# A change to a kernel

A Trainium2 kernel in raw Bass. Each change is traced through the code before it is run; then its result is given, and at the end why.

## The inputs

From the reference program:

~~~python
D_MODEL = 1024
BATCH = 1
SEQ = 1024
DEPTH = 1
N_MEM = 256
DN_HEADS = 4
DN_HEAD_DIM = 128
DN_CONV = 4
DN_CHUNK = 64
SA_HEADS = 4
SA_HEAD_DIM = 64
SA_KV_RANK = 128
IDX_HEADS = 8
IDX_DIM = 64
IDX_TOPK_MAX = 256
QBLOCK = 128
MEM_HEADS = 4
MEM_HEAD_DIM = 64
DN_WIDTH = DN_HEADS * DN_HEAD_DIM
SA_WIDTH = SA_HEADS * SA_HEAD_DIM
MEM_WIDTH = MEM_HEADS * MEM_HEAD_DIM
MIX_WIDTH = DN_WIDTH + SA_WIDTH + MEM_WIDTH
IN_SPLITS = (
    DN_WIDTH, DN_WIDTH, DN_WIDTH, DN_WIDTH, DN_HEADS, DN_HEADS,
    SA_WIDTH, SA_KV_RANK, SA_WIDTH, IDX_HEADS * IDX_DIM, IDX_DIM, IDX_HEADS,
    MEM_WIDTH, MEM_WIDTH,
)
IN_WIDTH = sum(IN_SPLITS)
DEEPNORM_ALPHA = (2.0 * DEPTH) ** 0.25
DEEPNORM_BETA = (8.0 * DEPTH) ** -0.25
LN_EPS = 1e-5
RMS_EPS = 1e-6
kernel_name = 'hybrid_deltanet_dsa_memory_deepnorm'
_drawn_inputs = setup_inputs
def setup_inputs(seed: int = 0) -> dict:
    key = jax.random.key(seed)
    ks = jax.random.split(key, 14)
    nrm = jax.random.normal
    x = nrm(ks[0], (BATCH, SEQ, D_MODEL), jnp.float32)
    mem = nrm(ks[1], (BATCH, N_MEM, D_MODEL), jnp.float32)
    w_in = nrm(ks[2], (DEPTH, D_MODEL, IN_WIDTH), jnp.float32) * D_MODEL ** -0.5
    v0 = 2 * DN_WIDTH
    w_in = w_in.at[:, :, v0:v0 + DN_WIDTH].multiply(DEEPNORM_BETA)
    conv_w = nrm(ks[3], (DEPTH, DN_CONV, 3 * DN_WIDTH), jnp.float32) * DN_CONV ** -0.5
    dn_a_log = jnp.log(jax.random.uniform(ks[4], (DEPTH, DN_HEADS), jnp.float32, 1.0, 16.0))
    dt = jnp.exp(jax.random.uniform(ks[5], (DEPTH, DN_HEADS), jnp.float32,
                                    float(np.log(1e-3)), float(np.log(1e-1))))
    dn_dt_bias = dt + jnp.log(-jnp.expm1(-dt))
    dn_norm_w = 1.0 + 0.02 * nrm(ks[6], (DEPTH, DN_HEAD_DIM), jnp.float32)
    kv_norm_w = 1.0 + 0.02 * nrm(ks[7], (DEPTH, SA_KV_RANK), jnp.float32)
    w_uk = nrm(ks[8], (DEPTH, SA_HEADS, SA_KV_RANK, SA_HEAD_DIM), jnp.float32) * SA_KV_RANK ** -0.5
    w_uv = nrm(ks[9], (DEPTH, SA_HEADS, SA_KV_RANK, SA_HEAD_DIM), jnp.float32) * (SA_KV_RANK ** -0.5 * DEEPNORM_BETA)
    w_mem_kv = nrm(ks[10], (DEPTH, D_MODEL, 2 * MEM_WIDTH), jnp.float32) * D_MODEL ** -0.5
    w_mem_kv = w_mem_kv.at[:, :, MEM_WIDTH:].multiply(DEEPNORM_BETA)
    w_out = nrm(ks[11], (DEPTH, MIX_WIDTH, D_MODEL), jnp.float32) * (MIX_WIDTH ** -0.5 * DEEPNORM_BETA)
    ln_g = 1.0 + 0.02 * nrm(ks[12], (DEPTH, D_MODEL), jnp.float32)
    ln_b = 0.02 * nrm(ks[13], (DEPTH, D_MODEL), jnp.float32)
    return {'x': x, 'mem': mem, 'w_in': w_in, 'conv_w': conv_w, 'dn_a_log': dn_a_log,
            'dn_dt_bias': dn_dt_bias, 'dn_norm_w': dn_norm_w, 'kv_norm_w': kv_norm_w,
            'w_uk': w_uk, 'w_uv': w_uv, 'w_mem_kv': w_mem_kv, 'w_out': w_out,
            'ln_g': ln_g, 'ln_b': ln_b}
def setup_inputs(seed=0):
    import zlib
    import numpy as np
    out = dict(_drawn_inputs(seed))
    spreads = {}
    factors = {'mem': 6.608,
     'dn_a_log': 2.915,
     'dn_norm_w': 59.472,
     'kv_norm_w': 26.665,
     'w_uk': 2.796,
     'w_mem_kv': 5.886,
     'ln_g': 8.359,
     'ln_b': 7.939}
    for name, (base, spread) in spreads.items():
        noise = np.random.default_rng([zlib.crc32(name.encode()), seed]).standard_normal(out[name].shape)
        drawn = base * np.exp(spread * noise) if base else spread * noise
        out[name] = __import__('jax').numpy.asarray(drawn.astype(out[name].dtype))
    for name, factor in factors.items():
        out[name] = (out[name] * factor).astype(out[name].dtype)
    return out
~~~

## The kernel

This version passes the check below. Parts that the changes do not touch are left out, as marked.

~~~python
from contextlib import ExitStack
import numpy as np
import concourse.bass as bass
from concourse import mybir
P = 128
SEQ, DM = 1024, 1024
NB = SEQ // P
KT = DM // P
NMEM = 256
DNH, DND = 4, 128
SAH, SAD, RANK = 4, 64, 128
IXH, IXD = 8, 64
# ... lines 13 to 27 left out
NLEV = 7
# ... lines 29 to 35 left out
STAGED_MEM = ("kmT", "vm")
N_SLOTS = 3
BLOCK_ORDER = (3, 4, 2, 5, 1, 6, 0, 7)
SELECT_ORDER = (3, 4, 2, 5, 6, 7)
PLACE = {b: n for n, b in enumerate(BLOCK_ORDER)}
XS_W = SAH * (SEQ + P)
MIXT_AT = 10240
Q_HI_AT, Q_FIRST_AT, QM_FIRST_AT = 6656, 512, 1024
# ... lines 44 to 50 left out
C_ID, C_TRI, C_NEG, C_CAUS, C_ONE, C_LEV, C_KT = 0, 128, 256, 384, 512, 640, 640 + (NLEV - LEV0) * 128
C_BIT = C_KT + SEQ
C_ALL = C_BIT + 32
def shape_constants():
# ... lines 55 to 61 left out
    for i in range(LEV0, NLEV):
        s = 1 << i
        at = C_LEV + (i - LEV0) * P
# ... lines 65 to 68 left out
def idx_chunks(b):
    w = (b + 1) * P
    return [(0, w)] if w <= 512 else [(0, w // 2), (w // 2, w)]
# ... lines 72 to 74 left out
N_SIDE_AHEAD = 16
N_LAST_FILLED = 5
SELECT_RATE = 0.82
def make_plan():
    plan = []
    add = plan.append
# ... lines 81 to 87 left out
    def select(n=1):
        done = 0
        while selection and done < n and not due:
            group = selection.pop(0)
# ... lines 92 to 116 left out
    add(("split", "k0"))
# ... lines 118 to 121 left out
    add(("ckvT", 1))
    add(("cTok", 0))
    add(("cTok", 1))
# ... lines 125 to 135 stand in the diff
    index_tiles = [("idx", b, j, c) for b in range(2, NB) for c in range(len(idx_chunks(b))) for j in range(IXH)]
    for i, e in enumerate(index_tiles):
        add(e)
# ... lines 139 to 145 left out
    first_block = BLOCK_ORDER[0]
    def woven(steps, todo):
        whole, at, n_units = sum(s for s in steps if not isinstance(s, tuple)), 0, len(todo)
        for s in steps:
            if isinstance(s, tuple):
                add(s)
                continue
            at += s
            owed[0] += SELECT_RATE
            update()
            while todo and n_units - len(todo) < n_units * at / whole:
                for e in todo.pop(0):
                    add(e)
                    silus[0] += e[0] == "silu"
            if silus[0] == 0:
                owed[0] -= select(int(owed[0] >= 1))
            silus[0] = 0
        assert not todo
    def scores(b, h):
        return [("sc", b, h, c) for c in range(len(idx_chunks(b)))]
    def pair(kind, h, *rest):
        return [(kind, h, a, *rest) for a in range(2)]
# ... lines 168 to 178 stand in the diff
        after = h + 1
        steps = [*pair("At", h), *pair("tok", h, 0), ("diag_load", h), 1, 1, *pair("tok", h, 2), 1, 1]
        for s in range(LEV0, NLEV):
            steps += [*pair("M", h, s), 1.5, 1.5]
            if not more and s < NLEV - 1:
                steps += [("cT", s - LEV0)]
            if s == NLEV - 1 and more:
# ... lines 186 to 193 stand in the diff
        for b in range(NB):
            if more:
# ... lines 196 to 202 stand in the diff
                steps += [("scanV", h, b), *scores(first_block, n), ("scanS", h, b), *(scores(first_block, 3) if b == NB - 1 else [])]
        if more:
            work, side = head(after, side[:16]), side[16:]
        else:
            work, side = side, []
        woven(steps, work)
    add(("finals",))
    def attention(b):
        units = [[("pT", b, k)] for k in range(b + 1)] + [[("mpT", b, i)] for i in range(2)]
        units[0].append(("rinv", b))
        for k in range(b + 1):
# ... lines 214 to 220 stand in the diff
        placed = sorted(((i + off) / (len(q) + off), qi, i) for qi, (off, q) in enumerate(queues) for i in range(len(q)))
        return [queues[qi][1][i] for _, qi, i in placed]
# ... lines 223 to 226 left out
    for e in [("msc", first_block, 0), ("msc", first_block, 1), ("deltanet_scale", first_block)]:
        add(e)
    for n, b in enumerate(BLOCK_ORDER):
        queues = [(0, attention(b))]
        if n:
            before = output(BLOCK_ORDER[n - 1])
            before[2].append(("deltanet_scale", b))
            queues.append((1, before))
        if n > 1:
            for e in normalise(BLOCK_ORDER[n - 2]):
# ... lines 237 to 243 stand in the diff
            for e in unit:
                add(e)
# ... lines 246 to 255 stand in the diff
    assert all(plan.index(("silu", h, 1)) < plan.index(("tok", h, 0, 1)) for h in range(DNH))
    return with_splits(plan)
def group_of(e):
# ... lines 259 to 261 left out
    if k == "proj":
# ... lines 263 to 268 left out
def with_splits(plan):
    groups = group_order(plan)
    steps, seen, done = [], set(), {e[1] for e in plan if e[0] == "split"}
    for e in plan:
        g = group_of(e)
        if g and g not in seen:
            seen.add(g)
            for ahead in groups[len(seen):len(seen) + 1]:
                if ahead not in done and ahead not in ("mk", "mv"):
                    steps.append(("split", ahead))
                    done.add(ahead)
        steps.append(e)
    return steps
# ... lines 282 to 288 stand in the diff
        return [("P", ("proj", *e[1:4]))] if e[4] == 0 else []
    if k == "side":
# ... lines 291 to 296 stand in the diff
        return [("D", ("S", e[1], e[2]))] * (e[2] < NB - 1) + [("D", ("O", e[1], e[2]))]
    if k == "tok":
        return [("L" if e[3] == 1 else "D", e)]
    return [(POOL_OF[k], e)] if k in POOL_OF else []
def group_columns():
    side = [OFF["qs"], OFF["qs"] + P, OFF["qm"], OFF["qm"] + P, *[OFF["za"] + i * P for i in range(4)],
            OFF["zs"], OFF["zs"] + P, OFF["zm"], OFF["zm"] + P]
    table = {"ki": [(OFF["ki"], IXD), (OFF["ba"], 2 * DNH), (OFF["wi"], IXH)], "ckv": [(OFF["ckv"], P)]}
    for i in range(4):
        table[f"qi{i}"] = [(OFF["qi"] + P * i, P)]
        for part in "qkv":
            table[f"{part}{i}"] = [(OFF[part + "a"] + P * i, P)]
    for i, at in enumerate(side):
# ... lines 310 to 313 left out
def build(nc, x, x_t, mem_t, w_groups, conv_t, dn_a_log, dn_dt_bias, dn_norm_w, kv_norm_w, wuk_r, w_uv, wmem_t, wout_t,
# ... lines 315 to 317 left out
    with ctx:
        def sb(name, cols):
            return ctx.enter_context(nc.sbuf_tensor(name, [P, cols], F32))
        def sb_r(name, cols):
            return ctx.enter_context(nc.sbuf_tensor(name, [P, cols], F32R))
        def sem(name):
            return ctx.enter_context(nc.semaphore(name))
        cst = sb("cst", C_ALL)
        base = nc.sbuf_base
# ... lines 327 to 344 left out
        kmT = over("kmT", 2 * KT * (DM + P) + 8 * P + SEQ, 2 * NMEM)
        vm = over("vm", 2 * KT * (DM + P) + 8 * P + SEQ + 2 * NMEM, 2 * NMEM)
        mix_hi = over("mix_hi", 2 * KT * (DM + P) + 8 * P + SEQ + 4 * NMEM, DM, F32R)
# ... lines 348 to 363 stand in the diff
        wuk = sb("wuk", SAH * SAD)
        wuv = sb("wuv", SAH * SAD)
        cw = sb("cw", 48)
        rows = sb("rows", 128 + 1 + 8)
        sc32 = sb("sc32", 16 * 32)
        hsc = sb("hsc", 16 + 16 + 6 * 8)
        dn_s = sb("dn_s", 2 * 128)
        vnew = sb("vnew", 2 * 128)
# ... lines 372 to 381 left out
        wout = wout_[:, :].rearrange("p (k n) -> p k n", k=KT)
        wout_lo = wout_lo_[:, :].rearrange("p (k n) -> p k n", k=KT)
        wout_hi = wout_hi_[:, :].rearrange("p (k n) -> p k n", k=KT)
# ... lines 385 to 407 left out
        def part_all(h, part):
            return q_odd if part == 0 and h % 2 else qkv[:, part, :].rearrange("p (a c) -> p a c", a=2)
# ... lines 410 to 423 left out
        def av(at, n):
            return arena[:, at:at + n]
        def xs_of(b):
            at = 0 if PLACE[b] % 2 else XS_W - SAH * (b + 1) * P
            return av(at, SAH * (b + 1) * P).rearrange("p (h n) -> p h n", h=SAH)
        pTb = [av(XS_W + i * 512, 512) for i in range(3)]
        latT = av(6144, 512)
# ... lines 431 to 436 stand in the diff
            return av(QM_FIRST_AT, 256).rearrange("p (m t) -> p m t", m=2) if n == 0 else qmTv[:, 1 - n % 2]
        mp = av(7168, 1024)
        mpT = [av(8192 + i * 512, 512) for i in range(2)]
        mix = av(9216, 1024)
        mixT = [av(MIXT_AT + i * 512, 512) for i in range(2)]
# ... lines 442 to 453 left out
        mxp, nmx = misc[:, 20:28], misc[:, 28:32]
        sums, rinv = misc[:, 32:40], misc[:, 40:48]
# ... lines 456 to 471 stand in the diff
        def vacated(key):
            return released_sem[bank_of[key]], use_of[key] - 1
        def first(key):
            return use_of[key] == 1
        def filled(key):
            return filled_sem[bank_of[key]], use_of[key]
        def released(key):
            return released_sem[bank_of[key]], use_of[key]
        def fill_of(key):
            return filled_sem[bank_of[key]]
        def release_of(key):
            return released_sem[bank_of[key]]
# ... lines 484 to 491 left out
        conv_done = sem("conv_done")
# ... lines 493 to 502 left out
        keys_scaled = sem("keys_scaled")
# ... lines 504 to 524 left out
        weights_hi_ready = sem("weights_hi_ready")
        weights_split = sem("weights_split")
        mix_hi_ready = sem("mix_hi_ready")
        mix_split = sem("mix_split")
# ... lines 529 to 531 left out
        order = {}
# ... lines 533 to 549 left out
            load_need[g] = total[i % N_SLOTS]
        side_stored = sem("side_results_stored")
        queries_back = [sem(f"queries_loaded{i}") for i in range(3)]
# ... lines 553 to 559 stand in the diff
        side_mem_back = sem("memory_keys_loaded")
        gates_back = [sem(f"gates_loaded{i}") for i in range(2)]
        staged = [e for e in plan if e[0] in STAGED_MEM or e[0] == "side" and e[3] == 3]
        staged_at = {e: i for i, e in enumerate(staged)}
# ... lines 564 to 576 left out
        def queries_loaded(n):
            return queries_back[query_buffer(n)], 32 * (1 if n == 0 else (n + 1) // 2)
        def mem_queries_loaded(n):
            return mem_queries_back[query_buffer(n)], 16 * (1 if n == 0 else (n + 1) // 2)
        def raw(name):
            at, n = 2048 * (place_of[name] % N_SLOTS), 256 if name in ("mk", "mv") else P
            return ring[:, at:at + KT * n].rearrange("p (k n) -> p k n", k=KT)
        def w_lo(name):
            at = 2048 * (place_of[name] % N_SLOTS)
            return ring_r[:, at:at + 1024].rearrange("p (k n) -> p k n", k=KT)
        def w_hi(name):
            at = 2048 * (place_of[name] % N_SLOTS) + 1024
            return ring_r[:, at:at + 1024].rearrange("p (k n) -> p k n", k=KT)
        def out_piece(view, name):
            j = int(name[3:])
            return view[:, 2 * (j % 4):2 * (j % 4) + 2, 512 * (j // 4):512 * (j // 4) + 512]
        block = ctx.enter_context(nc.Block())
        @block.sync
        def _(sp):
# ... lines 596 to 696 left out
            for i in range(2):
                half = slice(i * 512, (i + 1) * 512)
# ... lines 699 to 730 left out
        def _(pe):
            def group(dst, pairs):
                for i, (w, r) in enumerate(pairs):
                    last = nc.tensor.matmul(dst, w, r, start=(i == 0), stop=(i == len(pairs) - 1))
                return last
# ... lines 736 to 745 left out
            for e in plan:
# ... lines 747 to 837 left out
                elif k == "proj":
                    h, part, t, s = e[1:]
# ... lines 840 to 848 left out
                elif k == "tok":
                    h, a, part = e[1:]
# ... lines 851 to 935 left out
                elif k == "scanS":
# ... lines 937 to 941 left out
                    if b < NB - 1:
                        if not first(ks):
                            pe.wait_ge(*vacated(ks))
                        nc.tensor.matmul(ps(ks)[:, 0:P], blk(row(a, R_KD[h % 2]), i), vn, start=True, stop=True).then_inc(fill_of(ks), 1)
                    if not first(ko):
                        pe.wait_ge(*vacated(ko))
                    if b:
                        nc.tensor.matmul(ps(ko)[:, 0:P], part_block(h, 0, b), dn_s[:, (b % 2) * P:(b % 2 + 1) * P], start=True, stop=True)
                    nc.tensor.matmul(ps(ko)[:, P:2 * P], blk(row(a, R_ATT), i), vn, start=True, stop=True).then_inc(fill_of(ko), 1)
                elif k == "sc":
                    b, h, c = e[1:]
                    if (h, c) == (0, 0):
                        pe.wait_ge(head_queries_split, PLACE[b] + 1)
                        if PLACE[b] == 0:
                            for m in range(2):
                                for t in range(2):
                                    pe.wait_ge(*released(("kh", m, t)))
                    lo, hi = idx_chunks(b)[c]
# ... lines 960 to 966 stand in the diff
                        if PLACE[b] == 0:
                            pe.wait_ge(side_mem_back, 32)
                        pe.wait_ge(*mem_queries_loaded(PLACE[b]))
                    if not first(e):
                        pe.wait_ge(*vacated(e))
                    p0 = 64 * i
                    for m in range(2):
                        last = nc.tensor.matmul(ps(e)[:, m * 256:(m + 1) * 256], q_mem(PLACE[b])[p0:p0 + 64, m, :],
                                                kmT[p0:p0 + 64, m * 256:(m + 1) * 256], start=True, stop=True)
                    last.then_inc(fill_of(e), 1)
                elif k == "pT":
                    b, kt = e[1:]
                    if kt == 0:
                        pe.wait_ge(exps_ready, SAH * (PLACE[b] + 1))
                    if not first(e):
                        pe.wait_ge(*vacated(e))
                    for h in range(SAH):
                        last = tp(ps(e)[:, h * P:(h + 1) * P], xs_of(b)[:, h, kt * P:(kt + 1) * P])
                    last.then_inc(fill_of(e), 1)
# ... lines 986 to 995 left out
                elif k == "mpT":
# ... lines 997 to 1003 left out
                    last.then_inc(fill_of(e), 1)
                elif k == "o":
                    b = e[1]
                    pe.wait_ge(*released(("lat", b)))
                    if not first(e):
                        pe.wait_ge(*vacated(e))
                    for h in range(SAH):
                        nc.tensor.matmul(ps(e)[:, h * 64:(h + 1) * 64], latT[:, h * P:(h + 1) * P], wuv[:, h * 64:(h + 1) * 64], start=True, stop=True)
                    pe.wait_ge(*released(("mpT", b, 0)))
                    pe.wait_ge(*released(("mpT", b, 1)))
# ... lines 1014 to 1016 left out
                    last.then_inc(fill_of(e), 1)
                elif k == "mixT":
                    b, i = e[1:]
                    if i == 0:
                        pe.wait_ge(deltanet_scaled, PLACE[b] + 1)
                    else:
                        pe.wait_ge(*released(("o", b)))
                    if not first(e):
                        pe.wait_ge(*vacated(e))
                    for c in range(4):
# ... lines 1027 to 1045 stand in the diff
            dve_chain = ctx.enter_context(nc.semaphore("dve_chain"))
            steps = [0]
            def link(ins):
                steps[0] += 1
                ins.then_inc(dve_chain, 1)
                dve.wait_ge(dve_chain, steps[0])
# ... lines 1052 to 1055 left out
            def quad(ap):
                return ap.rearrange("p (b t) -> p b t", b=4)
            def scaled_by_decay(e, h, a, to):
# ... lines 1059 to 1064 stand in the diff
                if b == 0:
                    if h:
                        dve.wait_ge(o_stored, 16 * h)
# ... lines 1068 to 1080 left out
            for e in plan:
                k = e[0]
                if k == "x":
# ... lines 1084 to 1097 stand in the diff
                elif k == "cTok":
                    dve.wait_ge(*filled(e))
                    v.tensor_copy(sm[:, 4 * e[1]:4 * e[1] + 4, 0:P], quad(ps(e)[:, :])).then_inc(release_of(e), 1)
# ... lines 1101 to 1103 left out
                elif k == "kiT":
                    cols = slice(e[1] * 512, (e[1] + 1) * 512)
                    dve.wait_ge(key_hi_ready, order[e])
# ... lines 1107 to 1109 left out
                elif k == "qiT":
                    m, t = e[1:]
                    dve.wait_ge(query_hi_ready, order[e])
                    for odd in range(2):
                        hi = q2[0:64, 2 * m + odd, t * 512:(t + 1) * 512].bitcast(F32)
# ... lines 1115 to 1121 left out
                elif k == "idx":
                    b, j, c = e[1:]
                    lo, hi = idx_chunks(b)[c]
                    r = rbuf[(order[e] - 1) % 3]
                    at = score_at(b)
# ... lines 1127 to 1202 left out
                elif k == "gate_sums":
# ... lines 1204 to 1208 left out
                    v.tensor_tensor(s_dG, s_Gt, s_G, ALU.subtract).then_inc(gate_steps_by_dve, 1)
# ... lines 1210 to 1212 left out
                elif k == "kh":
                    m, t = e[1:]
                    dve.wait_ge(head_keys_hi_ready, order[e])
                    for odd in range(2):
                        h = 2 * m + odd
                        keys = keys_of(h)[:, t * 512:(t + 1) * 512]
# ... lines 1219 to 1228 stand in the diff
                    if (h, part, t) == (0, 1, 0):
# ... lines 1230 to 1244 stand in the diff
                        dve.wait_ge(scores_summed, seen["idx"])
                        dve.wait_ge(gate_steps_by_act, 2)
# ... lines 1247 to 1249 left out
                elif k == "KB":
# ... lines 1251 to 1258 left out
                    v.tensor_tensor(quad(row(a, R_KB)), quad(ps(key)[:, :]), bc(f_kb[:, qs_], P), ALU.mult).then_inc(keys_scaled, 1)
# ... lines 1260 to 1263 left out
                elif k == "tok" and e[3] == 2:
                    h, a, part = e[1:]
# ... lines 1266 to 1338 left out
                elif k == "sc":
                    b, h, c = e[1:]
                    lo, hi = idx_chunks(b)[c]
# ... lines 1342 to 1363 left out
                elif k == "rinv":
                    b = e[1]
                    dve.wait_ge(exps_ready, SAH * (PLACE[b] + 1))
                    dve.wait_ge(*released(("msc", b, 0)))
                    dve.wait_ge(*released(("msc", b, 1)))
                    if PLACE[b]:
                        dve.wait_ge(*released(("o", BLOCK_ORDER[PLACE[b] - 1])))
# ... lines 1371 to 1376 left out
                elif k == "mix_split":
                    b = e[1]
                    dve.wait_ge(mix_hi_ready, PLACE[b] + 1)
                    v.tensor_tensor(mix_lo[:, :], av(MIXT_AT, DM), mix_hi[:, :].bitcast(F32), ALU.subtract).then_inc(mix_split, 1)
                elif k == "mixT":
                    b, i = e[1:]
                    dve.wait_ge(*filled(e))
                    dve.wait_ge(gates_back[PLACE[b] % 2], 16 * (PLACE[b] // 2 + 1))
                    gate = zgT[:, PLACE[b] % 2, 4 * i:4 * i + 4, :]
                    if i == 0:
# ... lines 1387 to 1394 stand in the diff
                            dve.wait_ge(st_sem, 16 * PLACE[b])
                    dve.wait_ge(*filled(e))
# ... lines 1397 to 1402 left out
                elif k == "ln":
                    b = e[1]
                    dve.wait_ge(ln_rstd_refined, PLACE[b] + 1)
                    v.tensor_scalar(yres, yres, mv[:, 0:1], rstd, ALU.subtract, ALU.mult).then_inc(ln_scaled, 1)
# ... lines 1407 to 1412 left out
        def _(act):
            sc = nc.scalar
            act_chain = ctx.enter_context(nc.semaphore("act_chain"))
            steps = [0]
            def link(ins):
                steps[0] += 1
                ins.then_inc(act_chain, 1)
                act.wait_ge(act_chain, steps[0])
            def copy(dst, src, scale=1.0):
                return sc.activation(dst, src, ACT.Copy, scale=scale)
# ... lines 1423 to 1435 left out
            for e in plan:
# ... lines 1437 to 1477 left out
                elif k == "idx":
                    b, j, c = e[1:]
                    lo, hi = idx_chunks(b)[c]
# ... lines 1481 to 1495 left out
                elif k == "gates":
# ... lines 1497 to 1505 left out
                    sc.activation(crs, crs, ACT.Exp, scale=-0.5).then_inc(gate_steps_by_act, 1)
                elif k == "gate_sums":
# ... lines 1508 to 1510 left out
                    sc.activation(s_gl, s_Gt, ACT.Exp).then_inc(gate_steps_by_act, 1)
                elif k == "cT" and e[1] == 0:
                    act.wait_ge(*filled(e))
                    copy(c_half[0], ps(e)[:, :]).then_inc(release_of(e), 1)
                elif k == "kh":
                    m, t = e[1:]
                    act.wait_ge(*filled(e))
                    if m == 1:
                        act.wait_ge(conv_done, 6 * DNH)
                    for odd in range(2):
# ... lines 1521 to 1533 stand in the diff
                    n = h * 3 + (1, 0, 2).index(part)
                    act.wait_ge(*filled(key))
                    if n and t == 0:
                        act.wait_ge(conv_done, 2 * n)
                    copy(hbuf[:, 3 + t * 512:3 + (t + 1) * 512], ps(key)[:, :]).then_inc(release_of(key), 1)
                elif k == "silu":
                    h, part = e[1:]
                    n = h * 3 + (1, 0, 2).index(part)
                    act.wait_ge(conv_done, 2 * n + 2)
                    sc.activation(part_all(h, part), part_all(h, part), ACT.Silu).then_inc(silu_done, 1)
                elif k == "tok" and e[3] == 1:
# ... lines 1545 to 1548 left out
                    sc.activation(row(a, R_KD[h % 2]), ps(e)[:, :], ACT.Square).then_inc(k_squares_ready, 1)
                elif k == "tok" and e[3] == 0:
                    h, a = e[1:3]
                    act.wait_ge(*filled(e))
                    sc.activation(row(a, R_QSQ), ps(e)[:, :], ACT.Square).then_inc(release_of(e), 1)
# ... lines 1554 to 1584 left out
                        copy(o_head[:, b, :], ps(("O", h, b))[:, 0:P], s_eG[:, h * NB + b:h * NB + b + 1]).then_inc(state_outputs_ready, 1)
# ... lines 1586 to 1630 left out
        def _(pool):
            g = nc.gpsimd
            pool_chain = ctx.enter_context(nc.semaphore("pool_chain"))
            steps = [0]
            def link(ins):
                steps[0] += 1
                ins.then_inc(pool_chain, 1)
                pool.wait_ge(pool_chain, steps[0])
# ... lines 1639 to 1654 left out
            for e in plan:
# ... lines 1656 to 1679 left out
                elif k == "base":
# ... lines 1681 to 1687 left out
                    for i in range(BASE - 1):
                        m, n = BASE - 1 - i, i + 1
                        part = step_tmp[:, 0:m * n].rearrange("p (r c) -> p r c", c=n)
# ... lines 1691 to 1694 left out
                elif k == "finals":
                    pool.wait_ge(query_norms_ready, 1)
                    link(g.tensor_tensor(s_tmp, s_f, s_f, ALU.mult))
                    pool.wait_ge(output_squares_ready, DNH * NB)
# ... lines 1699 to 1703 left out
                    link(g.tensor_tensor(s_orn, s_orn, s_f, ALU.mult))
                elif k == "rstd":
                    b = e[1]
# ... lines 1707 to 1712 stand in the diff
                    m = mix[:, 0:512].rearrange("p (h d) -> p h d", h=4)
                    g.tensor_tensor(m, m, s_orn[:, 4 * b:4 * b + 4].unsqueeze(2).broadcast_to([P, 4, P]), ALU.mult).then_inc(deltanet_scaled, 1)
                elif k == "ln" and e[1] != BLOCK_ORDER[-1]:
                    b = e[1]
                    pool.wait_ge(ln_scaled, PLACE[b] + 1)
                    if PLACE[b] == 0:
# ... lines 1719 to 1721 left out
def kernel(**inputs):
# ... lines 1723 to 1730 left out
    for name, pieces in group_columns().items():
        at = 0
# ... lines 1733 to 1749 left out
    for name, a in laid.items():
        a = _np.ascontiguousarray(a)
        arrays[f"in_{name}"] = a
        args.append(nc.dram_tensor(f"in_{name}", a.shape, _mybir.dt.from_np(a.dtype), kind="ExternalInput").ap())
    for name, shape in (("side_q", (4, P, SEQ)), ("side_z", (KT, P, SEQ)), ("side_mem", (2, P, 2 * NMEM)), ("side_o", (NB, P, DNW)),
                        *((f"diag_{n}", (LANES * DIAG_ROW,)) for n in "uxy")):
        args.append(nc.dram_tensor(name, shape, _mybir.dt.float32, kind="Internal").ap())
    args.append(nc.dram_tensor("out_y", (1, SEQ, DM), _mybir.dt.float32, kind="ExternalOutput").ap())
# ... lines 1758 to 1760 left out
~~~

## The check

Each version is built for the chip and then run in the instruction-level simulator with its race detector on. The run must end, and the outputs must be finite and agree with the reference within bounds. A version can fail by a data race, a semaphore race, a deadlock, NaN or inf, wrong values, a read of memory that it has not written, or a refusal by the build. The simulator fills memory that was never written with NaN and refuses most reads of bytes that still belong to an earlier tile.

## Change 1, to the kernel above

~~~diff
--- before.py
+++ after.py
@@ -125,11 +125,16 @@
     def part_of(h, part, second=(), fourth=()):
         units = [[("proj", h, part, t, s)] for t in range(2) for s in range(4)]
         units[1] = [*second, *units[1]]
-        units[3] = [*fourth, *units[3], ("conv", h, part, 0)]
-        units[7] = [*units[7], ("conv", h, part, 1)]
+        units[3] = [*fourth, *units[3]]
+        if part < 2:
+            units[3].append(("conv", h, part, 0))
+            units[7].append(("conv", h, part, 1))
         return units
+    def value_part(h, rest):
+        taps = [("tap", h, t, j) for t in range(2) for j in range(4)]
+        return [*part_of(h, 2), *[[*u, tap] for u, tap in zip(rest, taps)], [("silu", h, 2)], *rest[len(taps):]]
     def head(h, rest):
-        return [*part_of(h, 1), *part_of(h, 0, [("silu", h, 1)]), [("silu", h, 0)], *part_of(h, 2), *rest[:1], [("silu", h, 2)], *rest[1:]]
+        return [*part_of(h, 1), *part_of(h, 0, [("silu", h, 1)]), [("silu", h, 0)], *value_part(h, rest)]
     side = [[("side", g, t, s)] for g in range(N_SIDE) for t in range(2) for s in range(4)]
     first_work = [*part_of(0, 1), [("kmT",)], [("gates",)], *part_of(0, 0, [("silu", 0, 1)]), [("vm",)], [("gate_sums",)]]
     n_units = len(first_work)
@@ -168,11 +173,11 @@
     def keys_in(h):
         return [*pair("tok", h, 1), ("ksum", h)]
     def keys_scaled(h):
-        return [*pair("GB", h), *pair("KB", h)]
+        return [*pair("GB", h), ("KB", h, 0)], [("KB", h, 1)]
     def product(h):
         return [*pair("U", h), ("diag_out", h)]
-    ahead = [*keys_in(0), 1, ("knorm", 0), 1, *keys_scaled(0), 1, 1, *pair("KBT", 0), 1, 1, *product(0), *[1] * 6, ("base", 0), *[1] * 6, ("diag_back", 0), 2]
-    woven(ahead, [[("silu", 0, 0)], *part_of(0, 2), *side[:1], [("silu", 0, 2)], *side[1:N_SIDE_AHEAD]])
+    ahead = [*keys_in(0), 1, ("knorm", 0), 1, *sum(keys_scaled(0), []), 1, 1, *pair("KBT", 0), 1, 1, *product(0), *[1] * 6, ("base", 0), *[1] * 6, ("diag_back", 0), 2]
+    woven(ahead, [[("silu", 0, 0)], *value_part(0, side[:N_SIDE_AHEAD])])
     side = side[N_SIDE_AHEAD:]
     for h in range(DNH):
         more = h + 1 < DNH
@@ -186,8 +191,9 @@
                 steps += [("knorm", after)]
             steps += pair("XY", h, s)
             if s == NLEV - 1 and more:
-                steps += keys_scaled(after)
-            steps += [1.5, 1.5]
+                steps += [*keys_scaled(after)[0], 1.5, *keys_scaled(after)[1], 1.5]
+            else:
+                steps += [1.5, 1.5]
             if s == NLEV - 2 and more:
                 steps += keys_in(after)
         steps += [*pair("nw", h), 1]
@@ -196,7 +202,7 @@
                 steps += {1: pair("KBT", after), 2: product(after), 4: [("base", after)], 6: [("diag_back", after)]}.get(b, [])
             if more or b < N_LAST_FILLED:
                 if not more:
-                    steps += [[("q_first",)], [("kh", 0, 0)], [("kh", 0, 1)], [("kh", 1, 0)], [("kh", 1, 1), ("qsplit", first_block)]][b]
+                    steps += [[("q_first",)], [("kh", 0, 0)], [("kh", 0, 1)], [("kh", 1, 0)], [("kh", 1, 1), ("qsplit", first_block), ("qsplit", BLOCK_ORDER[1])]][b]
                 steps += [("scanV", h, b), 1.2, ("scanS", h, b), 1]
             else:
                 n = b - N_LAST_FILLED
@@ -214,7 +220,9 @@
             units[k + 2].append(("lat", b, k))
         return units
     def output(b):
-        return [[("mixT", b, 0), ("mixT", b, 1)], [("mix_split", b)], [], [("y", b, 0)]]
+        return [[("mixT", b, 0), ("mixT", b, 1)], [("mix_split", b)], [], *[[("y", b, 0, s)] for s in range(4)]]
+    def second_half(b):
+        return [("y", b, 1, s) for s in range(4)]
     def normalise(b):
         return [("rstd", b), ("ln", b)]
     def merged(*queues):
@@ -237,7 +245,7 @@
                 add(e)
         if n + 1 < NB:
             nb = BLOCK_ORDER[n + 1]
-            queues.append((0.5, [[("qsplit", nb)], scores(nb, 0), *[scores(nb, h) for h in range(1, SAH)]]))
+            queues.append((0.5, [scores(nb, h) for h in range(SAH)]))
         if n < 2:
             queues.append((2, [[("split", f"out{i}")] for i in range(4 * n, 4 * n + 4)]))
         for unit in merged(*queues):
@@ -246,10 +254,12 @@
         if n + 1 < NB:
             add(("msc", nb, 0))
             add(("msc", nb, 1))
-        if n:
-            add(("y", BLOCK_ORDER[n - 1], 1))
-        add(("o", b))
-    for e in [*normalise(BLOCK_ORDER[-2]), *sum(output(BLOCK_ORDER[-1]), []), ("y", BLOCK_ORDER[-1], 1), *normalise(BLOCK_ORDER[-1])]:
+        if n + 2 < NB:
+            add(("qsplit", BLOCK_ORDER[n + 2]))
+        last = second_half(BLOCK_ORDER[n - 1]) if n else []
+        for e in [*last[:3], ("o", b), *last[3:]]:
+            add(e)
+    for e in [*normalise(BLOCK_ORDER[-2]), *sum(output(BLOCK_ORDER[-1]), []), *second_half(BLOCK_ORDER[-1]), *normalise(BLOCK_ORDER[-1])]:
         add(e)
     assert plan.index(("At", DNH - 1, 1)) < plan.index(("reach", 7))
     assert all(plan.index(("At", h - 1, 1)) < plan.index(("conv", h, 1, 0)) for h in range(1, DNH))
@@ -282,7 +292,7 @@
 POOL_OF = {"kiT": "P", "qiT": "P", "ckvT": "P", "smallT": "P", "cTok": "P", "idx": "D", "gate_sums": "P",
            "kmT": "P", "vm": "P", "cT": "P", "kh": "P", "GB": "D",
            "KBT": "L", "U": "L", "At": "D", "M": "D", "XY": "D", "nw": "D", "sc": "L",
-           "msc": "D", "mixT": "D", "y": "L", "pT": "D", "lat": "P", "mpT": "D", "o": "P"}
+           "msc": "A", "mixT": "A", "pT": "A", "mpT": "A", "lat": "O", "o": "O"}
 def tiles_of(e):
     k = e[0]
     if k == "proj":
@@ -291,6 +301,8 @@
         return [("P", e[:3])] if e[3] == 0 else []
     if k == "lat":
         return [("P", ("lat", e[1]))] if e[2] == 0 else []
+    if k == "y":
+        return [("Y", e[:3])] if e[3] == 0 else []
     if k == "scanV":
         return [("D", ("V", e[1], e[2]))]
     if k == "scanS":
@@ -348,16 +360,17 @@
         score = sb("score", SCORE_W)
         small = sb("small", NB * 144)
         qkvT = sb("qkvT", 3 * SEQ)
+        q_hi_odd = nc.alloc_sbuf_tensor_at("q_hi_odd_blocks", [P, 4 * P], F32R, offset=nc.sbuf_base)
+        stage = sb("stage", 512)
         kst_last = nc.alloc_sbuf_tensor_at("key_stack_last", [P, SEQ], F32R, offset=nc.sbuf_base)
         hbuf = sb("hbuf", 3 + SEQ)
-        stage = sb("stage", 512)
         at_ = nc.sbuf_base
         q2_ = nc.alloc_sbuf_tensor_at("q2", [P, IXH * SEQ], F32R, offset=at_)
         khi_ = nc.alloc_sbuf_tensor_at("khi", [P, SEQ], F32R, offset=at_ + 4 * IXH * SEQ)
         klo_ = nc.alloc_sbuf_tensor_at("klo", [P, SEQ], F32R, offset=at_ + 4 * (IXH + 1) * SEQ)
         o_head_ = sb("o_head", SEQ)
         kst_ = sb_r("key_stack", 3 * SEQ)
-        q_hi = nc.alloc_sbuf_tensor_at("q_hi", [P, 4 * P], F32R, offset=nc.sbuf_base + 4 * Q_HI_AT)
+        q_hi_even = nc.alloc_sbuf_tensor_at("q_hi_even_blocks", [P, 4 * P], F32R, offset=nc.sbuf_base + 4 * Q_HI_AT)
         q_first_lo = nc.alloc_sbuf_tensor_at("q_first_lo", [P, 4 * P], F32R, offset=nc.sbuf_base + 4 * Q_FIRST_AT)
         mix_lo = nc.alloc_sbuf_tensor_at("mix_lo", [P, DM], F32R, offset=nc.sbuf_base + 4 * MIXT_AT)
         arena = sb("arena", 24 * 512)
@@ -431,6 +444,8 @@
         c_half = [row(t, R_KD[0]) for t in range(2)]
         def q_raw(n):
             return av(Q_FIRST_AT, 512) if n == 0 else (q_odd_ if n % 2 else q_even_)[:, :]
+        def q_hi(n):
+            return (q_hi_odd if n % 2 else q_hi_even)[:, :]
         def q_lo(n):
             return (q_first_lo if n == 0 else q_odd_lo if n % 2 else q_even_lo)[:, :]
         def q_mem(n):
@@ -456,16 +471,17 @@
         mmx = misc[:, 48:52]
         bst, mv, rstd, ealog = hsc[:, 0:12], hsc[:, 12:14], hsc[:, 14:15], misc[:, 52:56]
         ss_k, ln_k, rs_k, f_kb, f_kd = (hsc[:, 16 + 8 * i:24 + 8 * i] for i in range(5))
-        pools = {"P": (0, 1), "L": (2, 3), "D": (4, 5, 6, 7)}
+        pools = {"P": (0, 1), "L": (2, 3), "D": (4, 5, 6, 7), "A": (4, 5, 6), "O": (0,), "Y": (1, 7)}
         banks = [ctx.enter_context(nc.psum_tensor(f"bank{i}", [P, 512], F32)) for i in range(8)]
         filled_sem = [sem(f"filled{i}") for i in range(8)]
         released_sem = [sem(f"released{i}") for i in range(8)]
-        bank_of, use_of, count = {}, {}, {k: 0 for k in pools}
+        bank_of, use_of, count, uses = {}, {}, {k: 0 for k in pools}, [0] * 8
         for e in plan:
             for pool, key in tiles_of(e):
                 n = count[pool]
                 bank_of[key] = pools[pool][n % len(pools[pool])]
-                use_of[key] = n // len(pools[pool]) + 1
+                uses[bank_of[key]] += 1
+                use_of[key] = uses[bank_of[key]]
                 count[pool] += 1
         def ps(key):
             return banks[bank_of[key]]
@@ -553,7 +569,6 @@
         mem_queries_back = [sem(f"mem_queries_loaded{i}") for i in range(3)]
         latent_weights_loaded = sem("latent_weights_loaded")
         head_keys_hi_ready = sem("head_keys_hi_ready")
-        head_queries_hi_ready = sem("head_queries_hi_ready")
         head_queries_split = sem("head_queries_split")
         o_stored = sem("head_outputs_stored")
         o_back = sem("head_outputs_loaded")
@@ -960,7 +975,7 @@
                     if not first(e):
                         pe.wait_ge(*vacated(e))
                     keys = keys_of(h)[:, lo:hi]
-                    group(ps(e)[:, 0:hi - lo], [(q_hi[:, h * P:(h + 1) * P], keys), (q_lo(PLACE[b])[:, h * P:(h + 1) * P], keys)]).then_inc(fill_of(e), 1)
+                    group(ps(e)[:, 0:hi - lo], [(q_hi(PLACE[b])[:, h * P:(h + 1) * P], keys), (q_lo(PLACE[b])[:, h * P:(h + 1) * P], keys)]).then_inc(fill_of(e), 1)
                 elif k == "msc":
                     b, i = e[1:]
                     if i == 0:
@@ -1027,19 +1042,23 @@
                         last = tp(ps(e)[:, c * P:(c + 1) * P], mix[:, (4 * i + c) * P:(4 * i + c + 1) * P])
                     last.then_inc(fill_of(e), 1)
                 elif k == "y":
-                    b, i = e[1:]
+                    b, i, s = e[1:]
+                    key = e[:3]
                     if PLACE[b] == 0:
-                        pe.wait_ge(weights_split, order["split", f"out{4 * i + 3}"])
-                    if i == 0:
-                        pe.wait_ge(mix_split, PLACE[b] + 1)
-                    if not first(e):
-                        pe.wait_ge(*vacated(e))
+                        pe.wait_ge(weights_split, order["split", f"out{4 * i + s}"])
+                    if s == 0:
+                        if i == 0:
+                            pe.wait_ge(mix_split, PLACE[b] + 1)
+                        if not first(key):
+                            pe.wait_ge(*vacated(key))
                     half = slice(i * 512, (i + 1) * 512)
-                    pairs = []
-                    for c in range(KT):
+                    for c in (2 * s, 2 * s + 1):
                         mh, ml = mix_hi[:, c * P:(c + 1) * P], mix_lo[:, c * P:(c + 1) * P]
-                        pairs += [(mh, wout_hi[:, c, half]), (mh, wout_lo[:, c, half]), (ml, wout_hi[:, c, half])]
-                    group(ps(e)[:, :], pairs).then_inc(fill_of(e), 1)
+                        nc.tensor.matmul(ps(key)[:, :], mh, wout_hi[:, c, half], start=(c == 0), stop=False)
+                        nc.tensor.matmul(ps(key)[:, :], mh, wout_lo[:, c, half], start=False, stop=False)
+                        last = nc.tensor.matmul(ps(key)[:, :], ml, wout_hi[:, c, half], start=False, stop=(c == KT - 1))
+                    if s == 3:
+                        last.then_inc(fill_of(key), 1)
         @block.vector
         def _(dve):
             v = nc.vector
@@ -1059,6 +1078,17 @@
                 dve.wait_ge(*filled(e))
                 dve.wait_ge(decays_scaled, 2 * h + a + 1)
                 v.tensor_tensor(row(a, to), ps(e)[:, :], row(a, R_DEC), ALU.mult).then_inc(release_of(e), 1)
+            def conv_tap(h, part, t, j):
+                y = part_all(h, part)[:, t, :]
+                at = 3 - j
+                tap = cw[:, at * 12 + part * 4 + h:at * 12 + part * 4 + h + 1]
+                shifted = hbuf[:, at + t * 512:at + (t + 1) * 512]
+                if j == 0:
+                    link(v.tensor_scalar(y, shifted, tap, None, ALU.mult))
+                elif j < 3:
+                    link(v.scalar_tensor_tensor(y, shifted, tap, y, ALU.mult, ALU.add))
+                else:
+                    v.scalar_tensor_tensor(y, shifted, tap, y, ALU.mult, ALU.add).then_inc(conv_done, 1)
             def add_outputs(h, b):
                 key = ("O", h, b)
                 o_ = o_head[:, b, :]
@@ -1084,14 +1114,10 @@
                     t, c = e[1:]
                     dve.wait_ge(x_hi_ready, order[e])
                     v.tensor_tensor(x_lo[:, t, c, :], x_raw[:, t, c, :], x_hi[:, t, c, :].bitcast(F32), ALU.subtract).then_inc(x_split, 1)
-                elif k == "split":
+                elif k == "split" and e[1][:3] != "out":
                     name = e[1]
                     dve.wait_ge(weights_hi_ready, order[e])
-                    if name[:3] == "out":
-                        hi, lo, whole = out_piece(wout_hi, name), out_piece(wout_lo, name), out_piece(wout, name)
-                    else:
-                        hi, lo, whole = w_hi(name), w_lo(name), raw(name)
-                    v.tensor_tensor(lo, whole, hi.bitcast(F32), ALU.subtract).then_inc(weights_split, 1)
+                    v.tensor_tensor(w_lo(name), raw(name), w_hi(name).bitcast(F32), ALU.subtract).then_inc(weights_split, 1)
                 elif k == "smallT":
                     dve.wait_ge(*filled(e))
                     v.tensor_copy(sm[:, :, P:P + 16], ps(e)[:, 0:NB * 16].rearrange("p (b c) -> p b c", b=NB)).then_inc(release_of(e), 1)
@@ -1219,10 +1245,6 @@
                         last = v.scalar_tensor_tensor(keys[64:128, :], ps(e)[64 * odd:64 * odd + 64, :], key_scale(h), keys[0:64, :].bitcast(F32),
                                                       ALU.mult, ALU.subtract)
                     last.then_inc(release_of(e), 1)
-                elif k == "qsplit":
-                    n = PLACE[e[1]]
-                    dve.wait_ge(head_queries_hi_ready, n + 1)
-                    v.tensor_tensor(q_lo(n), q_raw(n), q_hi[:, :].bitcast(F32), ALU.subtract).then_inc(head_queries_split, 1)
                 elif k == "conv":
                     h, part, t = e[1:]
                     dve.wait_ge(*released(("proj", h, part, t)))
@@ -1230,15 +1252,17 @@
                         dve.wait_ge(cw_sem, 16)
                     if t == 0 and part == 0 and h > 1:
                         dve.wait_ge(*filled(("O", h - 2, NB - 1)))
-                    if t == 0 and part and h:
-                        dve.wait_ge(*filled(("At", h - 1, 1) if part == 1 else ("tok", h - 1, 1, 2)))
-                    y = part_all(h, part)[:, t, :]
-                    tap = [cw[:, j * 12 + part * 4 + h:j * 12 + part * 4 + h + 1] for j in range(4)]
-                    shifted = [hbuf[:, j + t * 512:j + (t + 1) * 512] for j in range(4)]
-                    link(v.tensor_scalar(y, shifted[3], tap[3], None, ALU.mult))
-                    link(v.scalar_tensor_tensor(y, shifted[2], tap[2], y, ALU.mult, ALU.add))
-                    link(v.scalar_tensor_tensor(y, shifted[1], tap[1], y, ALU.mult, ALU.add))
-                    v.scalar_tensor_tensor(y, shifted[0], tap[0], y, ALU.mult, ALU.add).then_inc(conv_done, 1)
+                    if t == 0 and part == 1 and h:
+                        dve.wait_ge(*filled(("At", h - 1, 1)))
+                    for j in range(4):
+                        conv_tap(h, part, t, j)
+                elif k == "tap":
+                    h, t, j = e[1:]
+                    if j == 0:
+                        dve.wait_ge(*released(("proj", h, 2, t)))
+                        if t == 0 and h:
+                            dve.wait_ge(*filled(("tok", h - 1, 1, 2)))
+                    conv_tap(h, 2, t, j)
                 elif k == "ksum":
                     h = e[1]
                     if h == 0:
@@ -1387,8 +1411,9 @@
                         v.scalar_tensor_tensor(quad(mixT[0]), quad(ps(e)[:, :]), nrmw, gate, ALU.mult, ALU.mult).then_inc(release_of(e), 1)
                     else:
                         v.tensor_tensor(quad(mixT[1]), quad(ps(e)[:, :]), gate, ALU.mult).then_inc(release_of(e), 1)
-                elif k == "y":
-                    b, i = e[1:]
+                elif k == "y" and e[3] == 3:
+                    b, i = e[1:3]
+                    e = e[:3]
                     if i == 0:
                         dve.wait_ge(xr_sem, 16 * (PLACE[b] + 1))
                         if PLACE[b]:
@@ -1521,13 +1546,6 @@
                         h = 2 * m + odd
                         last = copy(keys_of(h)[0:64, t * 512:(t + 1) * 512], ps(e)[64 * odd:64 * odd + 64, :], key_scale(h))
                     last.then_inc(head_keys_hi_ready, 1)
-                elif k == "qsplit":
-                    n = PLACE[e[1]]
-                    act.wait_ge(*queries_loaded(n))
-                    if n:
-                        before = BLOCK_ORDER[n - 1]
-                        act.wait_ge(*filled(("sc", before, SAH - 1, len(idx_chunks(before)) - 1)))
-                    copy(q_hi[:, :], q_raw(n)).then_inc(head_queries_hi_ready, 1)
                 elif k == "proj" and e[4] == 3:
                     h, part, t = e[1:4]
                     key = ("proj", h, part, t)
@@ -1707,6 +1725,23 @@
                     pool.wait_ge(ln_rstd_ready, PLACE[b] + 1)
                     link(g.tensor_scalar(s_y[:, 0:1], mv[:, 1:2], LN_EPS, None, ALU.add))
                     refine(rstd, s_y[:, 0:1], s_tmp[:, 0:1]).then_inc(ln_rstd_refined, 1)
+                elif k == "qsplit":
+                    n = PLACE[e[1]]
+                    pool.wait_ge(*queries_loaded(n))
+                    if n == 0:
+                        pool.wait_ge(*filled(("M", DNH - 1, 1, NLEV - 1)))
+                    elif n == 1:
+                        pool.wait_ge(side_stored, 16 * len(staged))
+                    else:
+                        before = BLOCK_ORDER[n - 2]
+                        pool.wait_ge(*filled(("sc", before, SAH - 1, len(idx_chunks(before)) - 1)))
+                    link(g.tensor_copy(q_hi(n), q_raw(n)))
+                    g.tensor_tensor(q_lo(n), q_raw(n), q_hi(n).bitcast(F32), ALU.subtract).then_inc(head_queries_split, 1)
+                elif k == "split" and e[1][:3] == "out":
+                    name = e[1]
+                    pool.wait_ge(weights_hi_ready, order[e])
+                    g.tensor_tensor(out_piece(wout_lo, name), out_piece(wout, name), out_piece(wout_hi, name).bitcast(F32),
+                                    ALU.subtract).then_inc(weights_split, 1)
                 elif k == "deltanet_scale":
                     b = e[1]
                     pool.wait_ge(o_back, 16 * (PLACE[b] + 1))
~~~

### Trace

1. The hunks, in order.
- `part_of` / `value_part` / `head`: the convolution of part 2 becomes eight `("tap", h, t, j)` events, one per side unit. Touches `hbuf`, `qkv`, `conv_done`.
- `keys_scaled` now returns two lists, GB with KB 0, then KB 1. Plan order only.
- `qsplit` of place 1 moves into head 3. Later ones come two blocks ahead.
- `output` / `second_half`: `y` splits into four steps `s` per half.
- `POOL_OF`, `tiles_of`, `pools`: new tags A (4,5,6), O (0), Y (1,7). `use_of` is counted per bank.
- `q_hi_odd` lies over `stage`, which now stands before `hbuf`. `q_hi` gains a place argument.
- PE `sc` and `y` follow these shapes. `y` fills at `s == 3`.
- DVE gets `conv_tap` and `tap`, and loses `qsplit` and the out splits. ACT loses `qsplit`. Pool gains `qsplit` and the out splits.

2. Taps. `zip(rest, taps)` needs eight units. There are 12 side groups of 8 units, so 96: 16 go ahead, 16 go to each of heads 1, 2 and 3, and 32 remain. All eight taps are placed. For t=0, `at` runs 3, 2, 1, 0, reading `hbuf` columns up to 515. The t=1 copy writes from 515, so the two do not overlap. Taps 0 to 2 are linked, so each read-modify-write of `y` sees the one before. Tap 3 increments `conv_done` once per t, in the old order k, q, v. ACT overwrites `hbuf` for the next part only after `conv_done >= 2*n`, and those projections stand later in the plan. `tap` keeps the wait on `filled(("tok", h - 1, 1, 2))`. Closed.

3. `weights_split` is now incremented by DVE and by Pool. Can Pool's out0 increment stand in for a late DVE one? On Pool the out splits follow `finals`, which does `pool.wait_ge(output_squares_ready, DNH * NB)`. Those outputs come after scanS(3,7). In the last head all side units are used up by the last numeric step, at b=4, and scanS(3,7) is later on PE. PE's projections wait for their weight splits; that wait is in left-out lines, but the same semaphore serves it. On that reading the DVE increments come first. Closed as far as the lines show.

4. `qsplit` on Pool. Its operands are all in SBUF, so the rule that GpSimd has no PSUM access is kept. `link` waits between `tensor_copy` into `q_hi(n)` and the subtraction, which the Trainium skill's GPSIMD page would want only where cores cross. For n=1 the buffer is `stage`, and Pool waits `side_stored, 16 * len(staged)`, the total of the staged stores. For n>=2 it waits for the last `sc` of place n-2, the last reader of the same `q_hi` half. PE waits `head_queries_split, PLACE[b] + 1`. For n=0 the earlier occupant of arena columns 6656 to 7168 is in left-out row definitions, so `filled(("M", 3, 1, 6))` cannot be judged. No fault is visible.

5. Layout. `stage` (2048 bytes) and `hbuf` (4108 bytes) swap places with no net growth. `q_hi_odd` is 512 columns, exactly `stage`. `kst_last` is 1024 columns inside `hbuf`'s 1027. The rounding of `sbuf_base` after `hbuf` is not printed.

6. Tags. After the change `POOL_OF` says `"lat": "O"`, but `tiles_of` still holds `if k == "lat": return [("P", ("lat", e[1]))] if e[2] == 0 else []`, ahead of the last line that reads `POOL_OF`. So `lat` stays in pool P, banks 0 and 1. The question is whether its bank meets another open tile.

7. Users of P during the attention blocks. The P entries left in `POOL_OF` are kiT, qiT, ckvT, smallT, cTok, gate_sums, kmT, vm, cT and kh, besides `proj` and `side`. By the printed plan, none of them belongs to an attention block. Formerly `lat` and `o` took one P tile each per block, so `lat` kept one bank. Now `o` is in O, and `lat` is P's only tile per block. Hence it alternates: of any two consecutive blocks, one has `lat` on bank 0 and the other on bank 1, whatever the starting parity.

8. Pool Y. Its tiles are allocated at `s == 0` in the order y(3,0), y(3,1), y(4,0), and so on. With `n % 2`, half 0 always gets bank 1 and half 1 always bank 7.

9. Do `lat` on bank 1 and y half 0 overlap in time? `merged` sorts by `(i + off) / (len(q) + off)`. `output` has 3 + 4 = 7 units with off 1, so the four y steps stand at 4/8, 5/8, 6/8, 7/8 = 0.5, 0.625, 0.75, 0.875. `attention(b)` has b+3 units with off 0, and `lat(b, k)` goes to unit k+2.
- n=1, b=4: `lat` at 2/7 to 6/7, that is 0.286 to 0.857. y(3,0,0) falls inside.
- n=2, b=2: `lat` at 0.4, 0.6, 0.8. y(4,0,0) at 0.5 falls inside.
Other queues do not change the relative order of these two.

10. Follow the bank-1 case. If n=1 has `lat` on bank 1, PE issues lat(4,0) first. The tile then has use u on bank 1. At y(3,0,0) the key has use u+1, so it is not first, and PE executes `pe.wait_ge(*vacated(key))`, which is `released1 >= u`. That needs the release of ("lat",4). A tile is counted once, at `e[2] == 0`, so there is one fill and one release per block. The fill line is left out, but `o` waits on that one `released(("lat", b))`, and the latent sum is complete only with lat(4,4), at 0.857. PE runs its stream in order, so lat(4,2) onward stand behind the wait. The release can never come.

11. If the parity puts n=1 on bank 0, then n=2 has `lat` of block 2 on bank 1. PE issues lat(2,0) at 0.4, then meets y(4,0,0) at 0.5 and waits for ("lat",2), whose last parts stand at 0.6 and 0.8 behind it. The same cycle closes. Either parity therefore blocks, at block place 1 or 2. Could `vacated` pass early by a spare increment? `uses` counts each tile of the bank once, and each earlier tile is released once, so the count stops at u-1.

12. The other shared banks. `o` on bank 0 comes after its own block's `lat` has been released, by `pe.wait_ge(*released(("lat", b)))`. Half 1 on bank 7 is open across `o`, on a different bank. A on 4, 5, 6 meets D only through earlier D tiles in plan order. None of these adds a cycle.

13. Weighing. The taps, the mixed `weights_split` and the move of `qsplit` to Pool show no fault in printed lines. The `lat` tile left in P, against Y's bank 1, gives a PE wait on a release that depends on later PE instructions, on every schedule and for either parity. The forecast is a hang in the second or third attention block.

Verdict before the run: it deadlocks (chance of passing: 5 in 100).

### Result

The version was refused by the build.

~~~text
AssertionError: SBUF tensor q2_69 offset=154892 not aligned to 32
  line 1793, in kernel: build(nc, *args)
  line 368, in build: q2_ = nc.alloc_sbuf_tensor_at("q2", [P, IXH * SEQ], F32R, offset=at_)
~~~

## Trying a fix

The message puts `q2` at 154892, which is 12 past a multiple of 32. `hbuf` takes 4 x 1027 = 4108 bytes, also 12 over, so it starts at 150784, a multiple of 32. `stage` stood between `hbuf` and `at_`; the change put `hbuf` last, so `at_` takes its ragged end. A repair must supply an aligned end: 1032 columns end at 154912, where `q2` and `o_head` likely both start. Padding keeps `q_hi_odd` on `stage`; the other printed offsets follow whole multiples of 32. Behind the refusal stands the fault of steps 6 to 11: `tiles_of` leaves `lat` in P, where its bank 1 meets an open `y` half 0. It must agree with `POOL_OF`, which names O.

~~~diff
--- before.py
+++ after.py
@@ -301,5 +301,5 @@
         return [("P", e[:3])] if e[3] == 0 else []
     if k == "lat":
-        return [("P", ("lat", e[1]))] if e[2] == 0 else []
+        return [("O", ("lat", e[1]))] if e[2] == 0 else []
     if k == "y":
         return [("Y", e[:3])] if e[3] == 0 else []
@@ -364,5 +364,5 @@
         stage = sb("stage", 512)
         kst_last = nc.alloc_sbuf_tensor_at("key_stack_last", [P, SEQ], F32R, offset=nc.sbuf_base)
-        hbuf = sb("hbuf", 3 + SEQ)
+        hbuf = sb("hbuf", 8 + SEQ)
         at_ = nc.sbuf_base
         q2_ = nc.alloc_sbuf_tensor_at("q2", [P, IXH * SEQ], F32R, offset=at_)
~~~

`q2`, `khi` and `klo` start at multiples of 32, and the five added columns likely fill space that rounding took before. On bank 0 `lat` and `o` alternate: `o` waits for its block's `lat`, and the next `lat` for that `o`, both earlier in PE order, so the cycle with bank 1 is gone. The remaining risk is in left-out lines: other users of `q_odd_lo`, and the load order behind Pool's early `qsplit`. Chance of passing: 72 in 100.

The patched version passed the check.

The run confirms that the two hunks together pass the check, not on a chip. The padding cures the refused placement. No run tested the `lat` hunk alone, so the hang it answers is not proven. It gives up the alternation of `lat` over banks 0 and 1: the next block's `lat` now waits for `o`. Rounding `at_` up to a multiple of 32 would also mend the refusal. The start of `o_head` and the way the allocator rounded before are inferred, because the allocator's code is not printed.

## Why change 1 failed

An SBUF tensor placed by `alloc_sbuf_tensor_at` as in this kernel must start on a multiple of 32 bytes; the rule is the allocator's own assertion. `nc.sbuf_base` is not rounded up behind a tensor of ragged size. Before the change `stage` protected these lines: likely `sb` rounds a tensor's start, and 2048 bytes from an aligned start end aligned. Had nothing rounded, the passing kernel would have been refused too.

On a chip. The build refuses this version, so no program exists and nothing reaches a chip.

The trace in hindsight. Step 5 stood at the right place and left it: "The rounding of `sbuf_base` after `hbuf` is not printed." It compared sizes and overlaps but never took the new last allocation modulo an alignment. The printed width of `hbuf` and the swap were reason to suspect an explicit offset before looking for a deadlock.

Steps 6 to 11 describe a separate suspected fault. The alternation of `lat` between banks 0 and 1 and the positions 2/7 to 6/7 against 4/8 recount correctly, but no run reached the resulting hang: the first version was never built, and the patched version already has `lat` in O, bank 0, away from Y's banks 1 and 7. Step 13 forecast that hang, but the build refusal came before any run.

To carry over. When a change reorders or resizes SBUF allocations ahead of an `alloc_sbuf_tensor_at` whose offset is taken from `nc.sbuf_base`, check that the whole offset is still a multiple of 32. From an aligned start, the byte size of the tensor now just before it, modulo 32, gives the remainder of `nc.sbuf_base`.
